# A change to a kernel

A Trainium2 kernel in Tile. Each change is traced through the code before it is run; then its result is given, and at the end why.

## The inputs

From the reference program:

~~~python
D_MODEL = 1024
BATCH = 1
SEQ = 2048
DEPTH = 2
CHUNK = 64
PLE_DIM = 256
N_A = DEPTH // 2
N_B = DEPTH - N_A
POOL_WINDOWS = (2, 4, 8, 16)
N_POOL_GROUPS = len(POOL_WINDOWS)
POOL_GROUP_DIM = D_MODEL // N_POOL_GROUPS
POOL_WMAX = max(POOL_WINDOWS)
SB_HEADS = 16
SB_HEAD_DIM = D_MODEL // SB_HEADS
SB_SCALE = SB_HEAD_DIM ** -0.5
Q_BLOCK = 128
EPS = 1e-6
kernel_name = "yoco_pool_stickbreaking_hybrid"
_drawn_inputs = setup_inputs
def setup_inputs(seed: int = 0) -> dict:
    key = jax.random.key(seed)
    ks = jax.random.split(key, 20)
    D, C = D_MODEL, POOL_GROUP_DIM
    f32 = jnp.float32
    def nrm(k, shape, fan_in, gain=1.0):
        return jax.random.normal(k, shape, f32) * (gain * fan_in ** -0.5)
    def gain(k, shape):
        return 1.0 + 0.05 * jax.random.normal(k, shape, f32)
    return {
        "x": jax.random.normal(ks[0], (BATCH, SEQ, D), f32),
        "p": jax.random.normal(ks[1], (DEPTH, BATCH, SEQ, PLE_DIM), f32),
        "a_norm": gain(ks[2], (N_A, D)),
        "a_w_in": nrm(ks[3], (N_A, D, 2 * D), D),
        "a_w_group": nrm(ks[4], (N_A, N_POOL_GROUPS, C, C), C),
        "a_scale": gain(ks[5], (N_A, D)),
        "a_w_out": nrm(ks[6], (N_A, D, D), D, 0.5),
        "kv_norm": gain(ks[7], (D,)),
        "w_kv": nrm(ks[8], (D, 2 * D), D),
        "k_norm": gain(ks[9], (SB_HEAD_DIM,)),
        "b_norm": gain(ks[10], (N_B, D)),
        "b_w_in": nrm(ks[11], (N_B, D, 2 * D), D),
        "b_q_norm": gain(ks[12], (N_B, SB_HEAD_DIM)),
        "b_w_out": nrm(ks[13], (N_B, D, D), D, 0.5),
        "ple_w": nrm(ks[14], (DEPTH, PLE_DIM, D), PLE_DIM, 0.5),
        "ple_gate_w": nrm(ks[15], (DEPTH, D, D), D),
    }
def setup_inputs(seed=0):
    import zlib
    import numpy as np
    out = dict(_drawn_inputs(seed))
    spreads = {}
    factors = {'a_norm': 3.169,
     'a_scale': 4.426,
     'kv_norm': 6.002,
     'k_norm': 8.0,
     'b_norm': 5.954,
     'b_q_norm': 8.0}
    for name, (base, spread) in spreads.items():
        noise = np.random.default_rng([zlib.crc32(name.encode()), seed]).standard_normal(out[name].shape)
        drawn = base * np.exp(spread * noise) if base else spread * noise
        out[name] = __import__('jax').numpy.asarray(drawn.astype(out[name].dtype))
    for name, factor in factors.items():
        out[name] = (out[name] * factor).astype(out[name].dtype)
    return out
~~~

## The kernel

This version passes the check below. Parts that the changes do not touch are left out, as marked.

~~~python
import itertools
from contextlib import ExitStack
import concourse.bass as bass
import concourse.tile as tile
from concourse import mybir
from concourse._compat import with_exitstack
from concourse.masks import make_identity
F32 = mybir.dt.float32
F32R = mybir.dt.float32r
AF = mybir.ActivationFunctionType
ALU = mybir.AluOpType
AX = mybir.AxisListType
P = 128
D = 1024
S = 2048
KT = D // P
NH = 16
HD = 64
PLE = 256
W5 = 512
NSUB = S // W5
EPS = 1e-6
WIN = (2, 4, 8, 16)
STEPS = 22
HALO = 16
def f(ap):
    return ap.bitcast(F32)
@with_exitstack
def trunk_kernel(ctx, tc, x, xt, pt0, wut, cols, heads, zin, grp, aout, agate, aple,
                 bq, kv, bz, bout, bgate, bple, outt):
    nc = tc.nc
    V, A, G, T = nc.vector, nc.scalar, nc.gpsimd, nc.tensor
    cp = ctx.enter_context(tc.tile_pool(name="cp", bufs=1))
    dram = ctx.enter_context(tc.tile_pool(name="dram", bufs=1, space=bass.MemoryType.DRAM))
    ident = cp.tile([P, P], F32, name="ident")
    make_identity(nc, ident)
    ones = cp.tile([P, 1], F32, name="ones")
    V.memset(ones, 1.0)
    neghalf = cp.tile([P, 8], F32, name="neghalf")
    V.memset(neghalf, -0.5)
    rcnt = cp.tile([P, 4, HALO], F32, name="rcnt")
    for g, w in enumerate(WIN):
        V.memset(rcnt[:, g, :], 1.0 / w)
        for i in range(w - 1):
            V.memset(rcnt[:, g, i : i + 1], 1.0 / (i + 1))
    g_a = cp.tile([P, KT], F32, name="g_a")
    gains = cp.tile([P, 3 * KT], F32, name="gains")
    g_s, g_b, g_kv = (gains[:, i * KT : (i + 1) * KT] for i in range(3))
    gqk = cp.tile([P, 1], F32, name="gqk")
    r2all = cp.tile([P, NSUB, 4], F32, name="r2all")
    r2s = [r2all[:, s, :] for s in range(NSUB)]
    x2d = [[dram.tile([P, W5], F32, name=f"x2d{s}_{o}") for o in range(KT)] for s in range(NSUB)]
    x2p = [[dram.tile([P, 2, W5], F32, name=f"x2p{s}_{o}") for o in range(KT)] for s in range(NSUB - 1)]
    zd = [[dram.tile([P, W5], F32, name=f"zd{s}_{o}") for o in range(KT)] for s in range(NSUB)]
    qd = [[dram.tile([P, 2, W5], F32, name=f"qd{s}_{m}") for m in range(NH // 2)] for s in range(NSUB)]
    kd = [[dram.tile([P, 2, W5], F32, name=f"kd{s}_{m}") for m in range(NH // 2)] for s in range(NSUB)]
    vd = [[dram.tile([8, P, 4, P], F32, name=f"vd{s}_{b}") for b in range(2)] for s in range(NSUB)]
    ve = [[dram.tile([4, W5], F32, name=f"ve{s}_{b}") for b in range(2)] for s in range(NSUB)]
    wod = [dram.tile([P, 2, 2, 4, P], F32, name=f"wod{o}") for o in range(KT)]
    wgd = [dram.tile([P, 2, 2, 4, P], F32, name=f"wgd{o}") for o in range(KT)]
    wzd = [dram.tile([P, 2, 2, 4, P], F32, name=f"wzd{o}") for o in range(KT)]
    wld = [dram.tile([P, 2, 2, P], F32, name=f"wld{o}") for o in range(KT)]
    def rsqrt_mean(out_ap, ss, n, pool, tag):
        w = ss.shape[-1]
        ms = pool.tile([P, w], F32, tag=tag + "ms", name="ms")
        G.tensor_scalar(out=ms, in0=ss, scalar1=1.0 / n, scalar2=EPS, op0=ALU.mult, op1=ALU.add)
        G.tensor_tensor(out=out_ap, in0=ms, in1=neghalf[:, 0:w], op=ALU.pow)
    state = {"w": 0, "first": True, "raw": 0, "u": 0, "d": 0, "pin": True, "mid": None}
    split_once = {}
    pend = []
    def queue(**io_):
        ins = nc.sync.dma_start(**io_)
        if state["pin"]:
            tc.keep_in_program_order(ins)
        return ins
    def stored_late():
        now, pend[:] = list(pend), []
        for fn in now:
            fn()
    class Weights:
        def __init__(self, src, kts, c0, n, gain=None, kept=None, stay=lambda ins: ins):
            self.src, self.c0, self.n, self.gain, self.kept, self.stay = src, c0, n, gain, kept, stay
            self.kk = min(W5 // n, kts)
            self.units, self.raws = [], {}
            self.k0s = list(range(0, kts, self.kk))
        def part(self, half):
            return self.k0s if len(self.k0s) <= 4 and not half else self.k0s[4 * half : 4 * half + 4]
        def reread(self):
            if (self.kept, self.c0, 0) in split_once and not self.units:
                for k0 in self.part(0):
                    state["u"] += 1
                    self.units.append(wp[state["u"] % 2].tile([P, 2, self.kk, self.n], F32R, tag="wpair", name="wpair"))
                    queue(out=f(self.units[-1]), in_=split_once[self.kept, self.c0, k0])
        def fetch(self, half=0):
            for k0 in self.part(half):
                if (self.kept, self.c0, k0) in split_once:
                    continue
                state["raw"] += 1
                if state["raw"] % 3:
                    raw = io.tile([P, self.kk, self.n], F32, tag="io", name="wraw")
                else:
                    raw = wraw.tile([P, self.kk, self.n], F32, tag="wraw", name="wraw")
                queue(out=raw, in_=self.src[self.c0 // self.n, k0 // self.kk])
                self.raws[k0] = raw
        def convert(self, half=0):
            kk, n, gain, kept, c0 = self.kk, self.n, self.gain, self.kept, self.c0
            self.reread()
            for k0 in self.part(half):
# ... lines 109 to 111 left out
                pr = wp[state["u"] % 2].tile([P, 2, kk, n], F32R, tag="wpair", name="wpair")
                self.units.append(pr)
                raw = self.raws.pop(k0)
                if gain is None:
                    self.stay(A.copy(out=pr[:, 0], in_=raw))
                    state["w"] += 1
                    self.stay((G if state["w"] % 3 else V).tensor_tensor(
                        out=pr[:, 1], in0=raw, in1=f(pr[:, 0]), op=ALU.subtract))
                else:
                    for j in range(kk):
                        g = gain[:, k0 + j : k0 + j + 1]
                        A.activation(out=pr[:, 0, j], in_=raw[:, j], func=AF.Identity, scale=g)
                        V.scalar_tensor_tensor(out=pr[:, 1, j], in0=raw[:, j], scalar=g, in1=f(pr[:, 0, j]),
                                               op0=ALU.mult, op1=ALU.subtract)
                if kept is not None:
                    d = split_once[kept, c0, k0] = dram.tile([P, 2, kk, n], F32, name=f"{kept}_{c0}_{k0}")
                    pend.append(lambda d=d, pr=pr: queue(out=d, in_=f(pr)))
    def wst(units, kt, hl, c0, n=P):
        kk = units[0].shape[2]
        return units[kt // kk][:, hl, kt % kk, c0 : c0 + n]
    def product(pss_, units, acts, c0s, order=None, beside=(), begin=True, end=True):
        beside = iter(beside)
        order = order or range(len(acts))
        for kt in order:
# ... lines 136 to 143 left out
            if kt == order[-1] and state["mid"]:
                state.pop("mid")()
                state["mid"] = None
        for _ in beside:
            pass
    io = ctx.enter_context(tc.tile_pool(name="io", bufs=10))
    act = ctx.enter_context(tc.tile_pool(name="act", bufs=18))
    wboth = ctx.enter_context(tc.tile_pool(name="wboth", bufs=6))
    psboth = ctx.enter_context(tc.tile_pool(name="psboth", bufs=2, space=bass.MemoryType.PSUM))
    def pair(nm):
        return act.tile([P, 2, W5], F32R, tag="act", name=nm)
    def load_q(c, h):
        qa = io.tile([P, W5], F32R, tag="io", name="qa")
        qb = io.tile([P, W5], F32R, tag="io", name="qb")
        rows = qd[c][h // 2][h % 2 * HD : (h % 2 + 1) * HD]
        for l in range(2):
            nc.sync.dma_start(out=f(qa)[l * HD : (l + 1) * HD], in_=rows[:, l])
            nc.sync.dma_start(out=f(qb)[(1 - l) * HD : (2 - l) * HD], in_=rows[:, l])
        return qa, qb
    def load_k(kc, h):
        kk = io.tile([P, W5], F32R, tag="io", name="kk")
        rows = kd[kc][h // 2][h % 2 * HD : (h % 2 + 1) * HD]
        for l in range(2):
            nc.sync.dma_start(out=f(kk)[l * HD : (l + 1) * HD], in_=rows[:, l])
        return kk
    def load_v(kc, h):
        vv = io.tile([P, 4, P], F32R, tag="io", name="vv")
        nc.sync.dma_start(out=f(vv), in_=vd[kc][h // 8][h % 8])
        return vv
    def stored(src):
        units = []
        for u in [src[:, 0], src[:, 1]] if len(src.shape) == 5 else [src]:
            pr = wboth.tile([P, 2, u.shape[2], P], F32R, tag="wpair", name="wpair")
            nc.sync.dma_start(out=f(pr), in_=u)
            units.append(pr)
        return units
    early = {"v": [], "s": []}
    with ExitStack() as st:
        wraw = st.enter_context(tc.tile_pool(name="wraw", bufs=3))
        wpair = st.enter_context(tc.tile_pool(name="wpair", bufs=6))
        wp = (wpair, wboth)
        t2 = st.enter_context(tc.tile_pool(name="t2", bufs=2))
        psd = st.enter_context(tc.tile_pool(name="psd", bufs=4, space=bass.MemoryType.PSUM))
        pst = st.enter_context(tc.tile_pool(name="pst", bufs=2, space=bass.MemoryType.PSUM))
        def dense():
            state["d"] += 1
            return (psd if state["d"] % 3 else psboth).tile([P, W5], F32, tag="psd", name="psd")
        def turned():
            return pst.tile([P, 4, P], F32, tag="pst", name="pst")
        def tmp(nm):
            return t2.tile([P, W5], F32, tag="tmp", name=nm, bufs=8)
        hp = st.enter_context(tc.tile_pool(name="hp", bufs=1))
        halo = [[hp.tile([P, HALO], F32, name=f"halo{o}_{i}") for i in range(2)] for o in range(KT)]
        for o in range(KT):
            V.memset(halo[o][0], 0.0)
        def bcast(r, nm, rb=None):
            ps = turned()
            for j in range(4):
                ins = T.transpose(ps[:, j, :], r[:, j : j + 1].to_broadcast([P, P]), ident)
                if j == 0:
                    tc.keep_in_program_order(ins)
            if rb is None:
                rb = t2.tile([P, W5], F32, tag="rb", name="rb" + nm, bufs=1)
            A.copy(out=rb, in_=ps.rearrange("q j t -> q (j t)"))
            return rb
        def split(pr, src, lo):
            A.copy(out=pr[:, 0], in_=src)
            lo.tensor_tensor(out=pr[:, 1], in0=src, in1=f(pr[:, 0]), op=ALU.subtract)
        lag = []
        late = []
        def settle():
            while late:
                late.pop(0)()
        chunk = [{"zs": {}, "m": {}, "fold": {}} for _ in range(NSUB)]
        def load_x(s, q):
            xs = chunk[s].setdefault("xs", [])
            for o in (2 * q, 2 * q + 1):
                xin = io.tile([P, W5], F32, tag="io", name="xin")
                where = dict(out=xin, in_=xt[o * P : (o + 1) * P, s * W5 : (s + 1) * W5])
                if s or o:
                    queue(**where)
                else:
                    tc.keep_in_program_order(nc.scalar.dma_start(**where))
                xs.append(xin)
        def load_tokens(s, q):
            xn = pair("xn") if s else t2.tile([P, 2, W5], F32R, tag="t4", name="xn", bufs=4)
            xn = f(xn).rearrange("q e n -> q (e n)")
            t0 = s * W5 + q * P
            queue(out=xn, in_=x[0, t0 : t0 + P, :])
            chunk[s].setdefault("xn", []).append(xn)
        def prep(s):
            stay = (lambda ins: ins) if s else tc.keep_in_program_order
            xs, col = chunk[s]["xs"], chunk[s].setdefault("x", [])
            parts = t2.tile([P, 4], F32, tag="parts", name="parts")
            def squares(q):
                xn = chunk[s]["xn"][q]
                stay(A.activation(out=xn, in_=xn, func=AF.Square, accum_out=parts[:, q : q + 1]))
            def norm():
                r = t2.tile([P, 4], F32, tag="rx", name="rx")
                rsqrt_mean(r, parts, D, t2, "x")
                chunk[s]["r"] = r
            def all_squares():
                for q in range(4):
                    squares(q)
                    if q == 3:
                        norm()
                    yield
            if not s:
                chunk[0]["squares"] = all_squares()
            for o in range(KT):
                low = (lambda: None) if s else first_weights(o)
                pr = pair("xp")
                stay(A.copy(out=pr[:, 0], in_=xs[o]))
                stay(V.tensor_tensor(out=pr[:, 1], in0=xs[o], in1=f(pr[:, 0]), op=ALU.subtract))
                low()
                col.append(pr)
# ... lines 260 to 265 left out
        def load_first(g):
            wz0["c0"] = D + g * 256
            tc.keep_in_program_order(nc.scalar.dma_start(out=g_a, in_=cols[:, 0:KT]))
            for q in range(4):
                raw = (wraw if q < 3 else io).tile([P, 2, 256], F32, tag="wraw" if q < 3 else "io", name="wraw")
                queue(out=raw, in_=zin[4 + g, q])
                wz0["raw"].append(raw)
                load_x(0, q)
                if not q:
                    wz0["gs"] = load_gains()
        def first_weights(o):
            q, j = o // 2, o % 2
            raw, ga = wz0["raw"][q], g_a[:, o : o + 1]
            if not j:
                state["u"] += 1
                wz0["pair"].append(wp[state["u"] % 2].tile([P, 2, 2, 256], F32R, tag="wpair", name="wpair"))
# ... lines 282 to 284 left out
            def low():
                tc.keep_in_program_order(
                    V.scalar_tensor_tensor(out=pr[:, 1, j], in0=raw[:, j], scalar=ga, in1=f(pr[:, 0, j]),
                                           op0=ALU.mult, op1=ALU.subtract))
            def store():
                d = split_once["wi", wz0["c0"], 2 * q] = dram.tile([P, 2, 2, 256], F32, name=f"wz0_{q}")
                queue(out=d, in_=f(pr))
            if j:
                late.append(store)
            return low
        def first_beside():
            raws, wg = chunk[0]["fold"].pop(3)
            lead, folded = prep(0), fold(3, raws, wg)
            next(lead)
            next(lead)
            def behind():
                for kt in range(KT):
                    next(lead, None)
                    if kt == 4:
                        maps[3].convert()
                        wg.extend(maps[3].units)
                    if kt > 2:
                        next(folded, None)
                    if kt == 7:
                        maps[2].convert()
                    yield
                yield from folded
            return behind()
        def load_fold(g):
            raws = []
            wg = []
            for ct in range(2):
                raw = f(pair("uraw")).rearrange("q e n -> q (e n)")
                c0 = g * 256 + ct * P
                queue(out=raw, in_=wut[c0 : c0 + P, :])
                raws.append(raw)
            if g < 3:
                maps[g] = Weights(grp[g], 2, 0, 256, stay=tc.keep_in_program_order)
                maps[g].fetch()
            return raws, wg
        def fold(g, raws, wg):
# ... lines 326 to 328 left out
            def across(i):
                wt = pair("wt")
                src = raws[i % 2][:, i // 2 * W5 : (i // 2 + 1) * W5]
                stay(A.copy(out=wt[:, 0], in_=src))
                stay(V.tensor_tensor(out=wt[:, 1], in0=src, in1=f(wt[:, 0]), op=ALU.subtract))
                wts.append(wt)
            def mapped(i):
# ... lines 336 to 345 left out
                pr = wp[state["u"] % 2].tile([P, 2, 2, 256], F32R, tag="wpair", name="wpair")
                for e in range(2):
                    ga = g_a[:, 2 * i + e : 2 * i + e + 1]
                    stay(A.activation(out=pr[:, 0, e], in_=ps[:, e * 256 : (e + 1) * 256], func=AF.Identity, scale=ga))
                    stay(V.scalar_tensor_tensor(out=pr[:, 1, e], in0=ps[:, e * 256 : (e + 1) * 256], scalar=ga,
                                                in1=f(pr[:, 0, e]), op0=ALU.mult, op1=ALU.subtract))
                units.append(pr)
                d = split_once["wi", g * 256, 2 * i] = dram.tile([P, 2, 2, 256], F32, name=f"wu_{g}_{i}")
                pend.append(lambda: queue(out=d, in_=f(pr)))
            for i in range(4):
                across(i)
# ... lines 357 to 362 left out
        def turning(g):
            chunk[0]["fold"][g] = folded = fold(g, *chunk[0]["fold"][g])
            for kt in range(KT):
                if kt == 2:
                    maps[g].convert()
                if 2 < kt < 7:
                    next(folded)
                yield
        def second_beside(g):
            folded = chunk[0]["fold"].pop(g)
            if g == 2:
                folded = fold(g, *folded)
            for kt in range(KT):
                if g == 2 or kt > 3:
                    next(folded, None)
                if g == 2:
                    next(chunk[0]["squares"], None)
                yield
        def run_z(s, g, wz):
# ... lines 382 to 394 left out
            if "rb" not in ck:
                ck["rb"] = bcast(ck["r"], "x")
            gate_of(ck, g, pss2)
        def gate_of(ck, g, pss2):
            zs = []
            for k in range(2):
                zr, sg = tmp("zr"), tmp("sg")
                V.tensor_tensor(out=zr, in0=pss2[k], in1=ck["rb"], op=ALU.mult)
                A.activation(out=sg, in_=zr, func=AF.Sigmoid)
                G.tensor_tensor(out=zr, in0=zr, in1=sg, op=ALU.mult)
                zs.append(zr)
            ck["zs"][g] = zs
        def run_u(s, g, wu):
            ck, win = chunk[s], WIN[g]
            pss2 = [dense(), dense()]
            product(pss2, wu or ck["wu"].pop(g), ck["x"], (0, P), None, second_beside(g - 1) if g and not s else ())
            if "z3" in ck:
                ck["rb"] = bcast(ck["r"], "x")
                gate_of(ck, g, ck.pop("z3"))
            for k in range(2):
                o = 2 * g + k
                ub = t2.tile([P, HALO + W5], F32, tag="ub", name="ub", bufs=2)
                G.tensor_copy(out=ub[:, 0:HALO], in_=halo[o][s % 2])
                V.tensor_tensor(out=ub[:, HALO:], in0=pss2[k], in1=ck["rb"], op=ALU.mult)
                G.tensor_copy(out=halo[o][(s + 1) % 2], in_=ub[:, W5 : W5 + HALO])
                cur, lo, sh = ub, 0, 1
                while sh < win:
                    nx = t2.tile([P, HALO + W5], F32, tag="us", name="us", bufs=2)
                    lo += sh
                    (G if sh in (2, 4) else V).tensor_tensor(
                        out=nx[:, lo:], in0=cur[:, lo:], in1=cur[:, lo - sh : HALO + W5 - sh], op=ALU.add)
                    cur, sh = nx, sh * 2
                po = tmp("po")
                V.scalar_tensor_tensor(out=po, in0=cur[:, HALO:], scalar=1.0 / win, in1=ub[:, HALO:],
                                       op0=ALU.mult, op1=ALU.subtract)
                if s == 0:
                    t0 = t2.tile([P, HALO], F32, tag="t0", name="t0", bufs=1)
                    V.tensor_tensor(out=t0, in0=cur[:, HALO : 2 * HALO], in1=rcnt[:, g], op=ALU.mult)
                    V.tensor_tensor(out=po[:, 0:HALO], in0=t0, in1=ub[:, HALO : 2 * HALO], op=ALU.subtract)
                V.scalar_tensor_tensor(out=po, in0=po, scalar=g_s[:, o : o + 1], in1=ck["zs"][g][k],
                                       op0=ALU.mult, op1=ALU.mult)
                pr = ck["m"][o] = pair("mp")
                if g:
                    late.append(lambda pr=pr, po=po: split(pr, po, G))
                else:
                    split(pr, po, V)
        def whole(prs, nm):
            ts = []
            for pr in prs:
                ts.append(tmp(nm))
                G.tensor_tensor(out=ts[-1], in0=f(pr[:, 0]), in1=f(pr[:, 1]), op=ALU.add)
            return ts
        def run_o(s, b, wo):
            ck = chunk[s]
            ts = whole(ck["x"][2 * b : 2 * b + 2], "ta")
            pss2 = [dense(), dense()]
            if b < 2:
                product(pss2, wo, ck["m"], (0, P), [6, 7, 4, 5, 2, 3], end=False)
                if not b:
                    ck["o"] = pss2, wo, ts
                    return
                for (pss2, wo, ts), b in ((ck.pop("o"), 0), ((pss2, wo, ts), 1)):
                    product(pss2, wo, ck["m"], (0, P), [0, 1], begin=False)
                    residual(s, ts, pss2)
                return
            product(pss2, wo, ck["m"], (0, P))
            residual(s, ts, pss2)
        def residual(s, ts, pss2):
            ck = chunk[s]
            for t, ps in zip(ts, pss2):
                V.tensor_tensor(out=t, in0=ps, in1=t, op=ALU.add)
            for t in ts:
                pr = pair("x1")
                split(pr, t, V)
                ck.setdefault("x1", []).append(pr)
        def load_p(s):
            col = []
            for k in range(2):
                pin = io.tile([P, W5], F32, tag="io", name="pin")
                queue(out=pin, in_=pt0[0, k * P : (k + 1) * P, s * W5 : (s + 1) * W5])
                pr = pair("ple")
                split(pr, pin, V)
                col.append(pr)
            chunk[s]["p"] = col
        def run_g(s, b, wg, wl):
            ck = chunk[s]
            if b == 0:
                load_p(s)
            ts = whole(ck["x1"][2 * b : 2 * b + 2], "tx2")
            pss2, pls = [dense(), dense()], [dense(), dense()]
            product(pss2, wg, ck["x1"], (0, P))
            product(pls, wl, ck["p"], (0, P))
            sgs = [tmp("sg2"), tmp("sg2")]
            for k in range(2):
                A.activation(out=sgs[k], in_=pss2[k], func=AF.Sigmoid)
            for k in range(2):
                V.tensor_tensor(out=sgs[k], in0=pls[k], in1=sgs[k], op=ALU.mult)
                V.tensor_tensor(out=ts[k], in0=sgs[k], in1=ts[k], op=ALU.add)
            for k in range(2):
                o, t = 2 * b + k, ts[k]
                pend.append(lambda s=s, o=o, t=t: queue(out=x2d[s][o], in_=t))
                pr = pair("x2")
                split(pr, t, V)
                ck.setdefault("x2", []).append(pr)
            for k in range(2):
                o, t = 2 * b + k, ts[k]
                sq = tmp("sq")
                A.activation(out=sq, in_=t, func=AF.Square)
                if o:
                    na = t2.tile([P, W5], F32, tag="acc", name="acc")
                    G.tensor_tensor(out=na, in0=ck["acc"], in1=sq, op=ALU.add)
                    sq = na
                ck["acc"] = sq
        def scaled(s, n):
            ck = chunk[s]
            if n < 0:
                ck["rb2"], ck["whole"] = bcast(ck["r2"], "2"), []
            else:
                o, t = ck["whole"].pop(0)
                V.tensor_tensor(out=t, in0=t, in1=ck["rb2"], op=ALU.mult)
                pr = t2.tile([P, 2, W5], F32R, tag="t4", name="xz", bufs=4)
                split(pr, t, V)
                pend.append(lambda o=o, pr=pr: queue(out=x2p[s][o], in_=f(pr)))
            for o in (0, 1) if n < 0 else range(n + 2, min(n + 3, KT)):
                t = t2.tile([P, HALO + W5], F32, tag="us", name="xw", bufs=2)[:, 0:W5]
                queue(out=t, in_=x2d[s][o])
                ck["whole"].append((o, t))
        def run_kvq(s, kind, b, ws):
            ck = chunk[s]
            for j0 in (0, 2):
                if j0 and state["mid"]:
                    state.pop("mid")()
                    state["mid"] = None
                pss2 = [dense(), dense()]
                for kt in range(KT):
                    for i in range(2):
                        tk = slice((j0 + i) * P, (j0 + i + 1) * P)
                        for xh, wh in ((0, 0), (1, 0), (0, 1)):
                            T.matmul(pss2[i], ck["x2"][kt][:, xh, tk], wst(ws, kt, wh, 0, W5),
                                     start=(kt == 0 and xh == 0 and wh == 0), stop=(kt == KT - 1 and wh == 1))
                    if kt == 2:
                        stored_late()
                    turn = {(0, 3): 0, (2, 1): 1, (2, 4): 2}.get((j0, kt))
                    if turn is not None and s + 1 < NSUB and kind != "v":
                        n = 3 * (2 * "qk".index(kind) + b - 1) + turn
                        if -1 <= n < KT:
                            scaled(s, n)
                    while j0 == 0 and kt == KT - 1 and lag:
                        lag.pop(0)()
                    if kind != "q" and kt == 4 and s + 1 < NSUB:
                        next(ck["nxt"], None)
                if "r2" not in ck:
                    ps = turned()
                    for j in range(4):
                        T.matmul(ps[:, 0, j : j + 1], ck["acc"][:, j * P : (j + 1) * P], ones,
                                 start=True, stop=True)
                    ss = t2.tile([P, 4], F32, tag="ssx", name="ss2")
                    A.copy(out=ss, in_=ps[:, 0, 0:4])
                    rsqrt_mean(r2s[s], ss, D, t2, "x")
                    ck["r2"] = r2s[s]
                fins = [token_major(s, kind, b, j0 + i, pss2[i]) for i in range(2)]
                if kind == "v":
                    settle()
                    (early["v"] if s == NSUB - 1 and b else late).extend(fins)
                else:
                    for fin in fins:
                        fin()
                quarter = {("q", 1): 0, ("k", 0): 1, ("k", 1): 2, ("v", 0): 3}.get((kind, b))
                if quarter is not None and j0 == 0 and s + 1 < NSUB:
                    load_x(s + 1, quarter)
                    load_tokens(s + 1, quarter)
                    if "nxt" not in ck:
                        ck["nxt"] = prep(s + 1)
            if kind == "v" and b == 1 and s + 1 < NSUB:
                for _ in ck["nxt"]:
                    pass
        def token_major(s, kind, b, j, ps):
            tk = slice(j * P, (j + 1) * P)
            rj = chunk[s]["r2"][:, j : j + 1]
            ps8 = ps.rearrange("q (h d) -> q h d", d=HD)
            if kind == "v":
                if s == NSUB - 1 and b:
                    both = f(pair("vl"))
                    vr, vs = (both[:, e].rearrange("q (h d) -> q h d", d=HD) for e in range(2))
                else:
                    vr = t2.tile([P, 8, HD], F32, tag="tmp", name="vr", bufs=8)
                    vs = t2.tile([P, 8, HD], F32, tag="qn", name="vs", bufs=5)
                A.activation(out=vr, in_=ps8, func=AF.Identity, scale=rj)
                last = s == NSUB - 1 and b
                start = nc.sync.dma_start if last else nc.scalar.dma_start
                prev, chunk[s]["vr"] = chunk[s].get("vr"), vr
                start(out=ve[s][b][j : j + 1], in_=vr.rearrange("q h d -> q (h d)")[P - 1 : P])
                def shifted(stay=lambda ins: ins):
                    for lo, hi in ((0, 112), (112, P - 1)):
                        stay(start(out=vs[lo + 1 : hi + 1], in_=vr[lo:hi]))
                    if j:
                        stay(start(out=vs[0:1], in_=prev[P - 1 : P]))
                    elif s:
                        stay(start(out=vs[0:1].rearrange("q h d -> q (h d)"), in_=ve[s - 1][b][3:4]))
                    else:
                        V.memset(vs[0:1], 0.0)
# ... lines 596 to 601 left out
        def differences(s, b, j, vr, vs):
            if s == NSUB - 1 and b:
                stay = tc.keep_in_program_order
                vv = pair("vv").rearrange("q e (g n) -> q (e g) n", n=2 * HD).rearrange("q h (e d) -> q h e d", d=HD)
            else:
                stay = lambda ins: ins
                vv = t2.tile([P, 8, 2, HD], F32R, tag="t4", name="vv", bufs=4)
            stay(G.tensor_tensor(out=vs, in0=vs, in1=vr, op=ALU.subtract))
            stay(A.copy(out=vv[:, :, 0, :], in_=vs))
            stay(V.tensor_tensor(out=vv[:, :, 1, :], in0=vs, in1=f(vv[:, :, 0, :]), op=ALU.subtract))
            stay(queue(
                out=vd[s][b][:, :, j, :].rearrange("h q n -> q h n"), in_=f(vv).rearrange("q h e d -> q h (e d)")))
        def keyed(s, kind, b, j, ps8, rj):
            qs = t2.tile([P, 8, HD], F32, tag="tmp", name="qs", bufs=8)
            A.activation(out=qs, in_=ps8, func=AF.Identity, scale=rj)
            sq = t2.tile([P, 8, HD], F32, tag="tmp", name="sqq", bufs=8)
            A.activation(out=sq, in_=qs, func=AF.Square)
            ss = t2.tile([P, 8], F32, tag="ssq", name="ssq")
            V.tensor_reduce(out=ss, in_=sq, op=ALU.add, axis=AX.X)
            rq = t2.tile([P, 8], F32, tag="rq", name="rq")
            rsqrt_mean(rq, ss, HD, t2, "q")
            return lambda: normed(s, kind, b, j, qs, rq)
        def normed(s, kind, b, j, qs, rq):
            qn = t2.tile([P, 8, HD], F32, tag="qn", name="qn", bufs=5)
            tc.keep_in_program_order(
                V.tensor_tensor(out=qn, in0=qs, in1=rq.unsqueeze(2).to_broadcast([P, 8, HD]), op=ALU.mult))
            rows = chunk[s].setdefault((kind, b), [])
            rows.append(qn)
            if j < 3:
                return
            def finish(m):
# ... lines 633 to 638 left out
                hl = t2.tile([P, 2, W5], F32R, tag="t4", name="hl", bufs=4)
                if kind == "k":
                    split(hl, pt, V)
                else:
                    A.activation(out=hl[:, 0], in_=pt, func=AF.Identity, scale=gqk)
                    V.scalar_tensor_tensor(out=hl[:, 1], in0=pt, scalar=gqk, in1=f(hl[:, 0]),
                                           op0=ALU.mult, op1=ALU.subtract)
                queue(out=(kd if kind == "k" else qd)[s][4 * b + m], in_=f(hl))
            for m in range(4):
                lag.append(lambda m=m: finish(m))
        def load_gains():
            nc.scalar.dma_start(out=gains, in_=cols[:, KT:])
            gs = t2.tile([P, 2], F32, tag="gs", name="gs", bufs=1)
            nc.scalar.dma_start(out=gs, in_=heads)
            return gs
        def join_gains(gs):
            V.scalar_tensor_tensor(out=gqk, in0=gs[:, 1:2], scalar=HD ** -0.5, in1=gs[:, 0:1],
                                   op0=ALU.mult, op1=ALU.mult)
        steps = []
        for s in range(NSUB):
            for g in (3, 2, 1, 0):
                def load(g=g, s=s, z=0):
                    if not s and not z:
                        return (None,)
                    return (Weights(zin, KT, z * D + g * 256, 256, g_a, "wi"),)
# ... lines 664 to 674 left out
                    def load(wsrc=wsrc, base=base, b=b, gain=gain, s=s, kind=kind):
                        return (Weights(wsrc, KT, base + b * W5, W5, gain),)
                    steps.append((load, lambda *w, s=s, kind=kind, b=b: run_kvq(s, kind, b, *w)))
        def keep(src, kts, k0, o, dst, gain=None):
            raw = io.tile([P, kts, P], F32, tag="io", name="kraw")
            queue(out=raw, in_=src[o, k0 // kts])
            def parted():
                pr = t2.tile([P, 2, kts, P], F32R, tag="t4", name="kpair", bufs=4)
                if gain is None:
                    split(pr, raw, G)
                else:
                    for j in range(kts):
                        g = gain[:, k0 + j : k0 + j + 1]
                        A.activation(out=pr[:, 0, j], in_=raw[:, j], func=AF.Identity, scale=g)
                        V.scalar_tensor_tensor(out=pr[:, 1, j], in0=raw[:, j], scalar=g, in1=f(pr[:, 0, j]),
                                               op0=ALU.mult, op1=ALU.subtract)
                pend.append(lambda: queue(out=dst, in_=f(pr)))
            waiting.append(parted)
        waiting = []
# ... lines 694 to 706 left out
        warm = t2.tile([P, 1], F32, tag="warm", name="warm", bufs=1)
        tc.keep_in_program_order(A.activation(out=warm, in_=ones, func=AF.Identity, scale=ones))
# ... lines 709 to 711 left out
        fed = [load() for load, _ in steps]
        def feed(i, act_, half=0):
            for w in fed[i] if i < len(steps) else ():
                if w and w.part(half):
                    getattr(w, act_)(half)
        for i, (_, run) in enumerate(steps):
            wide = i + 1 < len(steps) and any(w and len(w.k0s) > 4 for w in fed[i + 1])
            if i:
# ... lines 720 to 727 left out
                def mid(i=i):
                    feed(i + 1, "convert", 1)
                    feed(i + 2, "fetch")
# ... lines 731 to 748 left out
            if (8 if s else 10) <= step < (20 if s + 1 < NSUB else 16):
                kept.pop(0)()
                if s + 1 < NSUB and 12 <= step < (16 if s else 18):
                    kept.pop(0)()
            run(*[w and w.units for w in fed[i]])
        assert not kept
# ... lines 755 to 757 left out
    with ExitStack() as st:
        kap = st.enter_context(tc.tile_pool(name="kap", bufs=1))
        ppool = st.enter_context(tc.tile_pool(name="ppool", bufs=12))
        t2 = st.enter_context(tc.tile_pool(name="s2", bufs=2))
        psa = st.enter_context(tc.tile_pool(name="psa", bufs=2, space=bass.MemoryType.PSUM))
        pso = st.enter_context(tc.tile_pool(name="pso", bufs=2, space=bass.MemoryType.PSUM))
        psl = st.enter_context(tc.tile_pool(name="psl", bufs=2, space=bass.MemoryType.PSUM))
        NK = 4
        kaps = [kap.tile([P, W5], F32, name=f"kap{i}") for i in range(NK)]
        zeros = kap.tile([P, 1], F32, name="zeros")
        V.memset(zeros, 0.0)
        ahead = kap.tile([P, W5], F32, name="ahead")
        G.memset(ahead, 0.0)
        G.affine_select(out=ahead[:, W5 - P :], in_=ahead[:, W5 - P :], pattern=[[-1, P]], compare_op=ALU.is_gt,
                        fill=1.0, base=0, channel_multiplier=1)
        kcount = [0]
        due, now, tail = [], [0], [0]
        def soon(k, fn):
            if tail[0]:
                fn()
                return lambda: None
            item = (now[0] + k, len(due), fn)
            due.append(item)
            def force():
                if item in due:
                    due.remove(item)
                    fn()
            return force
        def settle(n=None):
            while due and (n is None or min(due, key=lambda d: d[0])[0] <= n):
                item = min(due, key=lambda d: d[0])
                due.remove(item)
                item[2]()
        def stay(ins):
            return ins if tail[0] else tc.keep_in_program_order(ins)
        def load_ends(c):
            raw = t2.tile([8, W5], F32, tag="tmp", name="ends", bufs=4)
            for b in range(2):
                nc.sync.dma_start(out=raw[4 * b : 4 * b + 4], in_=ve[c][b])
            def turned():
                pt = psa.tile([P, 4, 8], F32, tag="psa", name="psae")
                for m in range(4):
                    T.transpose(pt[:, m, :], raw[:, m * P : (m + 1) * P], ident[0:8, 0:8])
                en = t2.tile([P, NH // 2, 4], F32, tag="en", name="en")
                A.copy(out=en.rearrange("q (b m) j -> q m b j", b=2), in_=pt.rearrange("q m (b j) -> q m b j", b=2))
                ends[c] = en
            return turned
        def front(st, j):
            w = (j + 1) * P if st["diag"] else W5
            r0 = W5 - w
            ps = psl.tile([P, W5], F32, tag="psl", name="psl")
# ... lines 809 to 815 left out
            def scan():
                pp = ppool.tile([P, W5], F32, tag="pp", name="pp")
                if st["diag"]:
                    V.tensor_tensor_scan(out=pp[:, r0:][:, ::-1], data0=kp[:, r0:][:, ::-1],
                                         data1=ahead[:, r0:][:, ::-1], initial=1.0, op0=ALU.mult, op1=ALU.max)
                else:
                    V.tensor_tensor_scan(out=pp[:, ::-1], data0=kp[:, ::-1], data1=zeros.to_broadcast([P, W5]),
                                         initial=st["carry"][j], op0=ALU.mult, op1=ALU.add)
                st["carry"][j] = pp[:, r0 : r0 + 1]
                st["a"].append((pp, r0))
            return scan
        def turn(st, kt):
            j0 = kt if st["diag"] else 0
            pt = psa.tile([P, W5], F32, tag="psa", name="psa")
            for j in range(j0, 4):
                pp, r0 = st["a"][j]
                T.transpose(pt[:, j * P : (j + 1) * P], pp[:, r0 + kt * P : r0 + (kt + 1) * P], ident)
            at = t2.tile([P, 2, W5], F32R, tag="at", name="at", bufs=3)
            cs = slice(j0 * P, W5)
            A.copy(out=at[:, 0, cs], in_=pt[:, cs])
            V.tensor_tensor(out=at[:, 1, cs], in0=pt[:, cs], in1=f(at[:, 0, cs]), op=ALU.subtract)
            st["at"][kt] = at
        def gather(st, kt):
            cs = slice((kt if st["diag"] else 0) * P, W5)
            if st["diag"] and kt == 0:
                st["o"].append(pso.tile([P, W5], F32, tag="pso", name="pso"))
            po, at, vv = st["o"][0], st["at"].pop(kt), st["v"]
            T.matmul(po[:, cs], vv[:, kt, :], at[:, 0, cs], start=(st["diag"] and kt == 0), stop=False)
            T.matmul(po[:, cs], vv[:, kt, :], at[:, 1, cs], start=False, stop=(st["last"] and kt == 3))
            if st["last"] and kt == 3:
                half, os, ob, c, h2 = st["h"] % 2, st["os"], st["ob"], st["c"], st["h"] // 2
                mine, other = slice(half * HD, (half + 1) * HD), slice((1 - half) * HD, (2 - half) * HD)
                def gated():
                    zt = t2.tile([P, W5], F32, tag="zt", name="zt", bufs=1)
                    nc.sync.dma_start(out=zt, in_=zd[c][h2])
                    for j in range(4):
                        js = slice(j * P, (j + 1) * P)
                        stay(A.activation(out=os[:, js], in_=os[:, js], func=AF.Identity,
                                          bias=ends[c][:, h2, j : j + 1]))
                    G.tensor_tensor(out=os, in0=os, in1=zt, op=ALU.mult)
                soon(1, lambda: stay(A.copy(out=ob[mine], in_=po[other])))
                soon(2, lambda: stay(A.copy(out=os[mine], in_=po[mine])))
                if half:
                    soon(3, lambda: V.tensor_tensor(out=os, in0=os, in1=ob, op=ALU.add))
                    soon(4, gated)
                    soon(6, lambda: outs[c].append(os))
        def dense():
            if tail[0] and tail[0] % 4:
                tail[0] += 1
                return psl.tile([P, W5], F32, tag="psl", name="psdt")
            if tail[0]:
                tail[0] += 1
            return psboth.tile([P, W5], F32, tag="psd", name="psd")
        def piecewise(ps, units, acts, c0):
            n = len(acts)
            for kt in range(n):
                T.matmul(ps, wst(units, kt, 0, c0), acts[kt][:, 0], start=(kt == 0), stop=False)
                yield
                T.matmul(ps, wst(units, kt, 0, c0), acts[kt][:, 1], start=False, stop=False)
                yield
                T.matmul(ps, wst(units, kt, 1, c0), acts[kt][:, 0], start=False, stop=(kt == n - 1))
                yield
        def pair_up(c):
            if len(ogs[c]) < len(outs[c]):
                os = outs[c][len(ogs[c])]
                pr = pair("og")
                stay(A.copy(out=pr[:, 0], in_=os))
                soon(1, lambda: (V if tail[0] else G).tensor_tensor(
                    out=pr[:, 1], in0=os, in1=f(pr[:, 0]), op=ALU.subtract))
                ogs[c].append(pr)
        def gate_z(c):
            xs = chunk[c]["x2"] if c == NSUB - 1 else []
            for o in range(len(xs), KT):
                pr = pair("xz")
                nc.sync.dma_start(out=f(pr), in_=x2p[c][o])
                xs.append(pr)
            if c == NSUB - 1:
                ps = (psl if "w" in early else psa).tile([P, 4, P], F32, tag="psl" if "w" in early else "psa", name="psar")
                for j in range(4):
                    T.transpose(ps[:, j, :], r2s[c][:, j : j + 1].to_broadcast([P, P]), ident)
                rb = kap.tile([P, W5], F32, tag="rb", name="rb")
                A.copy(out=rb, in_=ps.rearrange("q j t -> q (j t)"))
            for o in range(KT):
                wz = early.pop("w") if "w" in early else stored(wzd[o])
                ps = dense()
                yield from piecewise(ps, wz, xs, 0)
                zr = t2.tile([P, W5], F32, tag="tmp", name="zr", bufs=4)
                if c == NSUB - 1:
                    V.tensor_tensor(out=zr, in0=ps, in1=rb, op=ALU.mult)
                def silu(o=o, zr=zr, ps=ps):
                    sg = t2.tile([P, W5], F32, tag="tmp", name="sgz", bufs=4)
                    if c < NSUB - 1:
                        stay(A.copy(out=zr, in_=ps))
                        stay(A.activation(out=sg, in_=ps, func=AF.Sigmoid))
                    else:
                        stay(A.activation(out=sg, in_=zr, func=AF.Sigmoid))
                    G.tensor_tensor(out=zr, in0=zr, in1=sg, op=ALU.mult)
                    nc.sync.dma_start(out=zd[c][o], in_=zr)
                soon(1, silu)
                if c == 0:
                    pair_up(NSUB - 1)
        POSTZ = 8 * 24
        HELD = 3 * 24
        POST = 8 * 24 + 8 * 31 + 2
        def post(c):
            pin = t2.tile([P, 2, W5], F32, tag="pin", name="pin", bufs=1)
# ... lines 922 to 926 left out
            for o in range(KT):
                wo = stored(wod[o])
                xr = t2.tile([P, W5], F32, tag="tmp", name="xr", bufs=4)
                nc.sync.dma_start(out=xr, in_=x2d[c][o])
                ps = dense()
                yield from piecewise(ps, wo, og, 0)
                V.tensor_tensor(out=xr, in0=ps, in1=xr, op=ALU.add)
                pr = pair("x3")
                def halves(pr=pr, xr=xr):
                    stay(A.copy(out=pr[:, 0], in_=xr))
                    G.tensor_tensor(out=pr[:, 1], in0=xr, in1=f(pr[:, 0]), op=ALU.subtract)
                made = soon(1, halves)
                x3.append(pr)
            pt_ = []
            for k in range(2):
                pr = t2.tile([P, 2, W5], F32R, tag="ple", name="ple")
                A.copy(out=pr[:, 0], in_=pin[:, k])
                V.tensor_tensor(out=pr[:, 1], in0=pin[:, k], in1=f(pr[:, 0]), op=ALU.subtract)
                pt_.append(pr)
            yield
            made()
            late = []
            for o in range(KT):
# ... lines 950 to 953 left out
                sg = t2.tile([P, W5], F32, tag="tmp", name="sg", bufs=4)
# ... lines 955 to 957 left out
                made()
                V.tensor_tensor(out=sg, in0=pl, in1=sg, op=ALU.mult)
                (V if tail[0] else G).tensor_tensor(out=sg, in0=sg, in1=f(x3[o][:, 1]), op=ALU.add)
                summed = soon(2, lambda o=o, sg=sg: V.tensor_tensor(out=sg, in0=sg, in1=f(x3[o][:, 0]), op=ALU.add))
                def finish(o=o, sg=sg, summed=summed):
                    summed()
                    nc.sync.dma_start(out=outt[o * P : (o + 1) * P, c * W5 : (c + 1) * W5], in_=sg)
                if late:
                    late.pop()()
                late.append(finish)
                if c:
                    pair_up(c - 1)
                yield
            late.pop()()
            yield
        last_z = gate_z(0)
        def beside(c):
            if c == NSUB - 1:
                for cz in range(c, 0, -1):
                    yield from gate_z(cz)
                for _ in range(POSTZ - HELD):
                    next(last_z)
                    yield
                return
            if c == NSUB - 2:
                yield from last_z
            yield from post(c + 1)
        def widths(n, lag):
            i, j = divmod(n - lag, 4)
            if not 0 <= i < len(slots):
                return 0
            c, _, kc = slots[i]
            return (4 if kc < c else (j + 1 if not lag else 4 - j)) * P
        def shares(n0, n1, total):
            scan, turned_, gathered = ([widths(n, lag) for n in range(n0, n1)] for lag in (0, LAG_T, LAG_G))
            vector = [(0.15 + 0.0022 * a if a else 0.0) + (0.14 + 0.00105 * t if t else 0.0) for a, t in zip(scan, turned_)]
            tensor = [2 * max(0.109, 0.2265 * a / W5) * (a > 0) + 0.109 * t / P + 2 * max(0.109, 0.2265 * g / W5) * (g > 0)
                      for a, t, g in zip(scan, turned_, gathered)]
            part = lambda k: [max(0.5, (k * v - t) / 0.2265) + (AHEAD if n0 + i < LAG_T else 0)
                              for i, (v, t) in enumerate(zip(vector, tensor))]
            lo, hi = 0.0, 20.0
            for _ in range(60):
                mid = (lo + hi) / 2
                lo, hi = (mid, hi) if sum(part(mid)) < total else (lo, mid)
            return dict(zip(range(n0, n1), part(hi)))
        outs = {c: [] for c in range(NSUB)}
        ogs = {c: [] for c in range(NSUB)}
        slots = []
# ... lines 1006 to 1010 left out
        LAG_T, LAG_G = 6, 8
        AHEAD = 4
        stops = {}
        for n, (c, _, _) in enumerate(slots):
            stops[c] = 4 * (n + 1) + LAG_G + 7
        share = shares(0, stops[NSUB - 1], NSUB * POSTZ - HELD)
        done = set()
        ends = {}
        def begin(i):
            c, h, kc = slots[i]
            if kc == c:
                if h == 1:
                    early["ends"] = load_ends(c)
                os = head["os"] if h % 2 else t2.tile([P, W5], F32, tag="os", name="os", bufs=9)
                ob = head["ob"] if h % 2 else t2.tile([P, W5], F32, tag="ob", name="ob", bufs=1)
                head.clear()
                head.update(q=early.pop("q", None) or load_q(c, h), carry=[None] * 4, o=[], os=os, ob=ob)
            kk = early["k"].pop(0) if early["k"] else load_k(kc, h)
            active[i] = dict(head, c=c, h=h, k=kk, v=load_v(kc, h), diag=kc == c, last=kc == 0, a=[], at={})
        for n in range(4 * len(slots) + LAG_G):
# ... lines 1031 to 1036 left out
            if i < len(slots):
# ... lines 1038 to 1044 left out
                if "ends" in early and j == 2:
                    early.pop("ends")()
            if scan is not None:
                scan()
# ... lines 1049 to 1052 left out
            if n >= 4 and n % 4 == 1 and early["s"]:
                early["s"].pop(0)()
            if n >= LAG_G and n % 4 == 2 and early["v"]:
                early["v"].pop(0)()
            settle(n)
            i3, j3 = divmod(n - LAG_G, 4)
            if 0 <= i3 < len(slots):
                gather(active[i3], j3)
                if j3 == 3:
                    active.pop(i3)
            for c in range(NSUB - 1, 0, -1):
                if len(outs[c]) == 8 and c not in done:
                    done.add(c)
                    for _ in filler:
                        settle()
# ... lines 1068 to 1076 left out
def kernel(**inputs):
# ... lines 1078 to 1082 left out
    def columns(v):
        return _np.asarray(v).reshape(-1, P).T
    def packed(w, n, k):
        w = _np.asarray(w)
        kk = w.shape[0] // P // k
        return w.reshape(kk, k, P, -1, n).transpose(3, 0, 2, 1, 4)
    given = {n: _np.asarray(v) for n, v in inputs.items()}
    laid = {
# ... lines 1091 to 1096 left out
        "heads": _np.stack([_np.tile(given["k_norm"], 2), _np.tile(given["b_q_norm"][0], 2)], axis=1),
# ... lines 1098 to 1111 left out
    for name, v in laid.items():
        a = _np.ascontiguousarray(v)
        arrays[f"in_{name}_dram"] = a
        args.append(nc.dram_tensor(f"in_{name}_dram", a.shape, _mybir.dt.from_np(a.dtype), kind="ExternalInput").ap())
    args.append(nc.dram_tensor("out_0_dram", (D, S), F32, kind="ExternalOutput").ap())
# ... lines 1117 to 1121 left out
~~~

## The check

Each version is built for the chip and then run in the instruction-level simulator with its race detector on. The run must end, and the outputs must be finite and agree with the reference within bounds. A version can fail by a data race, a semaphore race, a deadlock, NaN or inf, wrong values, a read of memory that it has not written, or a refusal by the build. The simulator fills memory that was never written with NaN and refuses most reads of bytes that still belong to an earlier tile. Tile gives a tile its slot at its first write; tiles of one tag take their slots in the order in which the code first writes them, while other ready work may be reordered; a deadlock over slots is found when the kernel is built. The race detector takes semaphore waits and drains, with what follows from them, as order. Queue order serves between TensorE's matmuls and transposes, except in the row-tile case below; on another engine it does not order a compute instruction's write after an earlier compute instruction's read, whatever the distance. It also counts as data races, when nothing orders them, two engines on one PSUM bank and 32-partition quadrant, reads included; two matmuls from different row tiles of one tiling mode into one bank and quadrant; and two Pool instructions in which different Q7 cores both read or both write the same 16 partitions, the cores being counted from each operand's start partition. A wait on an engine's compute instruction covers its earlier compute instructions. Most reads of SBUF or PSUM bytes last written under another tensor's name are refused, padding included.

## Change 1, to the kernel above

~~~diff
--- before.py
+++ after.py
@@ -508,17 +508,17 @@
         def scaled(s, n):
             ck = chunk[s]
             if n < 0:
-                ck["rb2"], ck["whole"] = bcast(ck["r2"], "2"), []
-            else:
-                o, t = ck["whole"].pop(0)
-                V.tensor_tensor(out=t, in0=t, in1=ck["rb2"], op=ALU.mult)
-                pr = t2.tile([P, 2, W5], F32R, tag="t4", name="xz", bufs=4)
-                split(pr, t, V)
-                pend.append(lambda o=o, pr=pr: queue(out=x2p[s][o], in_=f(pr)))
-            for o in (0, 1) if n < 0 else range(n + 2, min(n + 3, KT)):
-                t = t2.tile([P, HALO + W5], F32, tag="us", name="xw", bufs=2)[:, 0:W5]
-                queue(out=t, in_=x2d[s][o])
-                ck["whole"].append((o, t))
+                ck["rb2"] = bcast(ck["r2"], "2")
+                return
+            pr = f(ck["x2"][n])
+            lo = t2.tile([P, HALO + W5], F32R, tag="us", name="xl", bufs=2)[:, 0:W5]
+            hi = t2.tile([P, HALO + W5], F32R, tag="ub", name="xh", bufs=2)[:, 0:W5]
+            G.tensor_tensor(out=f(lo), in0=pr[:, 0], in1=pr[:, 1], op=ALU.add)
+            V.tensor_tensor(out=f(lo), in0=f(lo), in1=ck["rb2"], op=ALU.mult)
+            A.copy(out=hi, in_=f(lo))
+            V.tensor_tensor(out=lo, in0=f(lo), in1=f(hi), op=ALU.subtract)
+            for l, half in enumerate((hi, lo)):
+                pend.append(lambda l=l, half=half: queue(out=x2p[s][n][:, l], in_=f(half)))
         def run_kvq(s, kind, b, ws):
             ck = chunk[s]
             for j0 in (0, 2):
~~~

### Trace

1. The diff has one hunk, all in `scaled(s, n)`.
- For `n < 0`: only `bcast(ck["r2"], "2")` stays. The two prefetches of `x2d[s][0]` and `x2d[s][1]` into tag "us" and the list `ck["whole"]` go.
- For `n >= 0`: the source becomes the SBUF pair `ck["x2"][n]` (pool `act`, tag "act", bufs 18). There are two new tiles, `lo` (tag "us", bufs 2) and `hi` (tag "ub", bufs 2), both float32r [128, 528] sliced to 512 columns. They replace `xz` (tag "t4", bufs 4).
- The instructions are a GpSimd add, a Vector multiply, a Scalar copy and a Vector subtract, then two deferred stores into `x2p[s][n][:, l]` appended to `pend`.

2. When `scaled` is called. `turn` is 0 at (j0 0, kt 3), 1 at (j0 2, kt 1) and 2 at (j0 2, kt 4). The index is `n = 3 * (2 * "qk".index(kind) + b - 1) + turn`.
- q, b=0: n = -3, -2, -1, so only -1 runs.
- q, b=1: n = 0, 1, 2.
- k, b=0: n = 3, 4, 5.
- k, b=1: n = 6, 7, and 8, which fails `n < KT`.

All eight columns are covered for s = 0, 1, 2, which matches `x2p` having `NSUB - 1` rows. The step list (lines 664 to 674) is left out. The `quarter` table in `run_kvq` implies the order q0, q1, k0, k1, v0.

3. When `pend` is emptied. `stored_late()` runs at `kt == 2` of each j0 pass, before the `turn` test of that kt. The code order within q, b=1 is:
- j0 0, kt 2: flush.
- kt 3: `scaled(0)`.
- j0 2, kt 1: `scaled(1)`.
- kt 2: flush, stores 0 and 1 issued.
- kt 4: `scaled(2)`.

In k, b=0:
- j0 0, kt 2: flush, store 2.
- kt 3: `scaled(3)`.
- j0 2, kt 1: `scaled(4)`.
- kt 2: stores 3 and 4.
- kt 4: `scaled(5)`.

In k, b=1 the first flush stores 5, then come `scaled(6)` and `scaled(7)`, and the flush at j0 2, kt 2 stores both. Other flush points in left-out lines could only bring stores earlier.

4. Do two slots of "us" and "ub" suffice? At most two tiles per tag wait for their stores: (0, 1), (3, 4) and (6, 7). Tile 2 needs the slot of tile 0, and tile 0's last reader is its store. That store is in code order at j0 2, kt 2, before `scaled(2)` at kt 4. Tile 3 needs tile 1's slot, released by the same flush. Tile 4 needs tile 2's slot, stored at k0, j0 0, kt 2, ahead of `scaled(4)`. Tile 6 takes tile 4's slot and tile 7 takes tile 5's slot, and both stores come earlier. Every first write waits only on a reader that precedes it in the code, so no cycle forms among these tiles.

5. Do the other users of the two tags collide? `run_u` allocates "ub" and "us" with `bufs=2`, the same count and the same 528 x 4 = 2112 bytes per partition.
- Before chunk s's `scaled(0)`: the `ub` of `run_u` is last read by the `po` and `halo` instructions inside `run_u`. The deferred `split(pr, po, G)` reads `po` (tag "tmp"), so both slots free up.
- After `scaled(7)`: its stores are issued inside k, b=1, well before `run_u(s+1)` allocates again.

6. Do the pinned stores form a cycle on the sync queue? `queue` pins each DMA in program order. The store of `lo` waits for the Vector subtract and the store of `hi` for the Scalar copy, and these wait for slot releases by earlier stores and for `rb2`. None of these depends on a later DMA. The old code also flushed one pinned store per `n` at the same points, and there are now two per `n`. The removed loads take away their waits on `x2d` and on "us". Tag "t4" loses a user, which relaxes it. `x2d` is still stored in `run_g` and read in `post`.

7. Is `ck["x2"][n]` alive and written? `run_g` writes both halves with `split(pr, t, V)` and appends them in order `o = 2 * b + k`, so index n is column block n. The matmuls `ck["x2"][kt][:, xh, tk]` read all eight pairs until v, b=1 ends, which is after `scaled(7)`. The new GpSimd read therefore does not lengthen any "act" lifetime.

8. Is `rb2` kept? Tag "rb" has `bufs=1`. `bcast(..., "2")` at n = -1 takes it after the chunk's `ck["rb"]` readers in `run_u` and `gate_of`. The readers of `rb2` remain the eight Vector multiplies. The printed `bcast(ck["r"], "x")` calls are in `run_z` and `run_u`, outside the q and k steps. `ck["r2"]` is set after the j0 0 pass of q0, before turn 2 at j0 2.

9. Are the operands legal?
- The GpSimd add reads two SBUF float32 views, both from partition 0 over 128 partitions, with no PSUM operand. Each core works on its own 16 partitions, and neighbouring Pool instructions start at partition 0 too. It has the form used in `whole`.
- The Vector multiply has two SBUF inputs in one start quadrant.
- The copy writes float32r `hi`. The subtract writes float32r `lo` in place from `f(lo)`, with an identical access pattern and no partial overlap.
- The first two writes go through `f(lo)` into a tile declared float32r. DMAs write `f(pr)` of such tiles elsewhere, and neither `lo` nor `hi` feeds a matmul directly. Whether the builder objects to an engine writing a float32 view of a float32r tile, the Trainium skill does not say. This stays a small open risk.
- The stores are `f(half)` float32 to float32 `x2p`, so there is no cast on the sync queue.

10. Is any unwritten byte read? Only columns 0:512 of `lo` and `hi` are written and read, and columns 512:528 are untouched. The first access to `lo` is the GpSimd write and the first access to `hi` is the Scalar write. `gate_z` loads the whole `x2p[c][o]`, and both halves `[:, 0]` and `[:, 1]` are written, in disjoint bytes. The lambda binds `l` and `half` by default arguments, and `s` and `n` belong to the call's own scope. Order: GpSimd write, Vector update, Scalar read, Vector overwrite, DMA read are all accesses to tiles, and Tile tracks them with semaphores. The subtract also reads `hi`, so it waits for the copy that read `lo`.

11. Values. Old: t * rb2, split into hi and lo. New: (hi + lo of x2) * rb2, split likewise, with half 0 = `hi` and half 1 = residual, as `enumerate((hi, lo))` gives. The sum restores t up to the rounding of the low half, and `whole` reconstructs residuals for `x1` in the same way. The error is of the size the three-product matmul in `piecewise` already drops.

12. Weighing. No fault follows from the printed lines. The riskiest new access is the first write of tile n+2 into a two-slot tag while stores are deferred. `if kt == 2: stored_late()` closes it, since it falls between turn 1 and turn 2, and again before turn 0. The remaining doubts are a builder check on the float32 view of `lo` and a slot cycle through left-out lines. The version is expected to pass.

Verdict before the run: it passes the check (chance of passing: 80 in 100).

### Result

The version passed the check.

## Why change 1 passed

A near version deadlocked:

~~~text
DeadlockException: Deadlock detected!
Tile xw_2785 (needed by I-2786, InstDMACopy from kernel.py::72) is waiting for a slot of tag 'us' of pool 't2' (bufs=2); all of that tag's slots are held by xw_2671, xw_2673.
Tile kpair_3007 (needed by I-3008, InstTensorCopy from kernel.py::210) is waiting for a slot of tag 't4' of pool 't2' (bufs=4); all of that tag's slots are held by hl_2816, hl_2825, hl_2834, hl_2843.
Tile pst_3097 (needed by I-3098, InstMatmult from kernel.py::637) is waiting for a slot of tag 'pst' (without tag= or offset=, a tile's tag is its name) of pool 'pst' (bufs=2); all of that tag's slots are held by pst_3079, pst_3088.
[cut]
~~~

From that version to this one:

~~~diff
--- before.py
+++ after.py
@@ -509,17 +509,15 @@
             ck = chunk[s]
             if n < 0:
-                ck["rb2"], ck["whole"] = bcast(ck["r2"], "2"), []
-            else:
-                o, t = ck["whole"].pop(0)
-                V.tensor_tensor(out=t, in0=t, in1=ck["rb2"], op=ALU.mult)
-                hi = t2.tile([P, HALO + W5], F32R, tag="ub", name="xh", bufs=2)[:, 0:W5]
-                A.copy(out=hi, in_=t)
-                V.tensor_tensor(out=t.bitcast(F32R), in0=t, in1=f(hi), op=ALU.subtract)
-                for l, half in enumerate((f(hi), t)):
-                    pend.append(lambda o=o, l=l, half=half: queue(out=x2p[s][o][:, l], in_=half))
-            for o in (0, 1) if n < 0 else range(n + 2, min(n + 3, KT)):
-                t = t2.tile([P, HALO + W5], F32, tag="us", name="xw", bufs=2)[:, 0:W5]
-                queue(out=t, in_=x2d[s][o])
-                ck["whole"].append((o, t))
+                ck["rb2"] = bcast(ck["r2"], "2")
+                return
+            pr = f(ck["x2"][n])
+            lo = t2.tile([P, HALO + W5], F32R, tag="us", name="xl", bufs=2)[:, 0:W5]
+            hi = t2.tile([P, HALO + W5], F32R, tag="ub", name="xh", bufs=2)[:, 0:W5]
+            G.tensor_tensor(out=f(lo), in0=pr[:, 0], in1=pr[:, 1], op=ALU.add)
+            V.tensor_tensor(out=f(lo), in0=f(lo), in1=ck["rb2"], op=ALU.mult)
+            A.copy(out=hi, in_=f(lo))
+            V.tensor_tensor(out=lo, in0=f(lo), in1=f(hi), op=ALU.subtract)
+            for l, half in enumerate((hi, lo)):
+                pend.append(lambda l=l, half=half: queue(out=x2p[s][n][:, l], in_=f(half)))
         def run_kvq(s, kind, b, ws):
             ck = chunk[s]
~~~

The tightest place is tag "us" (`bufs=2`), whose tiles now live until a store deferred through `pend`. The rule is Tile's, and the message shows it: a tile gets its slot at its first write, and that write waits until a holder's last reader is done.

In the near version `t` is the prefetched `xw` tile and also the source of a deferred store. At n = -1, `xw` for o = 0 and 1 fill both slots. `scaled(s, 0)` appends the store of tile 0 to `pend`, then at once issues `queue(out=t, in_=x2d[s][o])` for o = 2. `queue` pins both DMAs on the sync queue in program order, the load first, while `state["pin"]` is set; it starts True and no printed line clears it. The load waits for a slot that only the later store frees. The message names a DMA for `xw_2785` waiting on "us", held by `xw_2671` and `xw_2673`, likely o = 2 against o = 0 and 1. The "t4" and "pst" lines are likely stalls behind it.

The original kernel had the same prefetch, but stored from `xz` (tag "t4"), so `split(pr, t, V)` freed `xw` without a DMA.

The passing version has no prefetch: `lo` is allocated in the call that uses it and first written by GpSimd. `if kt == 2: stored_late()` issues the store of tile n before tile n + 2 is written.

On a chip. No chip run of this version is shown, and a pass in the simulator leaves that open.

The trace in hindsight. The deciding step is 4, built on the flush order of step 3: with two slots, each of tiles 2 to 7 finds an earlier tile's store already issued. The near version's deadlock shows that this was the real risk. The pass settles the doubt of step 9 for the build (a float32 write through `f(lo)` is accepted) and the doubt of step 12 about a slot cycle through left-out lines. Step 2 inferred the order q0, q1, k0, k1, v0 from the `quarter` table, and steps 7 and 8 rested on that order, the step list being left out.

To carry over. When a tile of a two-slot tag becomes the source of a deferred store, list in code order each first write to that tag and each flush, and check that the store freeing a slot is issued before the write that needs it. Take most care when that write is a DMA pinned on the same queue as the store.
